# A change to a kernel

A Trainium2 kernel in Tile. Each change is traced through the code before it is run; then its result is given, and at the end why.

## The inputs

From the reference program:

~~~python
D_MODEL = 1024
BATCH = 1
SEQ = 512
DEPTH = 2
GRID_W = 64
CTX_LEN = 256
N_MIXERS = 2
N_LAYERS_A = (DEPTH + N_MIXERS - 1) // N_MIXERS
N_LAYERS_B = DEPTH // N_MIXERS
N_MOD = 6
NORM_EPS = 1e-6
CHUNK = 128
GMLP_WIDTH = 2 * D_MODEL
GMLP_GROUP_CH = 128
GMLP_GROUPS = GMLP_WIDTH // GMLP_GROUP_CH
LN_EPS = 1e-5
RWKV_HEAD = 64
RWKV_HEADS = D_MODEL // RWKV_HEAD
DECAY_LORA = 64
AAA_LORA = 64
GATE_LORA = 160
GN_EPS = 64e-5
N_DIR = 2
N_GROUPS = 4
EXPERTS_PER_GROUP = 8
N_EXPERTS = N_GROUPS * EXPERTS_PER_GROUP
EXPERT_HIDDEN = 512
TOP_K = 2
MOE_BLOCK = 128
HEAD_DIM = 64
BLOCK = 128
A_HEADS = 8
A_KV_HEADS = 2
A_WINDOW = 128
B_HEADS = 8
B_CONFIGS = ((128, 1), (512, 4), (2048, 16))
NUM_BUCKETS = 32
MAX_DISTANCE = 2048
C_HEADS = 16
C_Q_RANK = 256
C_KV_RANK = 128
C_NOPE = 64
C_ROPE = 32
C_V = 64
ROPE_THETA = 10000.0
EPS = 1e-6
A_WIDTH = A_HEADS * HEAD_DIM
A_KV_WIDTH = A_KV_HEADS * HEAD_DIM
B_WIDTH = B_HEADS * HEAD_DIM
AB_WIDTH = A_WIDTH + B_WIDTH
def setup_inputs(seed=0):
    out = dict(first_inputs(seed))
    for name, value in second_inputs(seed + 1).items():
        if name != "x":
            out[name + "_2"] = value
    return out
def setup_inputs(seed=0):
    import zlib
    import numpy as np
    out = dict(_drawn_inputs(seed))
    spreads = {}
    factors = {'ga_b_in': 4.689,
     'ga_ln_g': 3.171,
     'ga_ln_b': 8.0,
     'ga_b_out': 4.057,
     'rw_w1': 6.46,
     'rw_w2': 7.443,
     'rw_a1': 2.755,
     'rw_k_k': 2.849,
     'rw_ln_g': 2.81,
     'rw_ln_b': 8.0,
     'moe_b_grp': 4.407,
     'moe_b_exp': 7.235,
     'norm_w_2': 8.0,
     'ab_sinks_2': 8.0,
     'c_q_norm_2': 8.0,
     'c_kv_norm_2': 8.0,
     'final_norm_2': 2.817}
    for name, (base, spread) in spreads.items():
        noise = np.random.default_rng([zlib.crc32(name.encode()), seed]).standard_normal(out[name].shape)
        drawn = base * np.exp(spread * noise) if base else spread * noise
        out[name] = jnp.asarray(drawn.astype(out[name].dtype))
    for name, factor in factors.items():
        out[name] = (out[name] * factor).astype(out[name].dtype)
    return out
~~~

## The kernel

This version passes the check below. Parts that the changes do not touch are left out, as marked.

~~~python
import math
from contextlib import ExitStack
import numpy as np
import concourse.bass as bass
import concourse.tile as tile
from concourse import mybir
from concourse.masks import make_identity
F32 = mybir.dt.float32
F32R = mybir.dt.float32r
BF = mybir.dt.bfloat16
I32 = mybir.dt.int32
U32 = mybir.dt.uint32
AF = mybir.ActivationFunctionType
OP = mybir.AluOpType
PSUM = bass.MemoryType.PSUM
DRAM = bass.MemoryType.DRAM
P = 128
# ... lines 18 to 21 left out
NE = 32
EPG = 8
RING = (7, 11)
FIXED = 2
HEAVY = (12, 10)
U = 64
# ... lines 28 to 53 left out
def split(nc, x, hi, lo):
    nc.scalar.copy(hi, x)
# ... lines 56 to 86 left out
class W2:
    def __init__(self, K, src, n=4096):
        self.t = []
        nb, raw = K.wn
        for o in range(0, n, 2048):
            m = min(2048, n - o)
            hi, lo = [K.wa.tile([P, 2048], F32R, name=t, tag=t, bufs=nb) for t in ("wh", "wl")]
            for c in range(0, m, RW):
                cs = slice(c, min(c + RW, m))
# ... lines 96 to 103 left out
    nc.tensor.matmul(ps, lhsT=a[0], rhs=b[0], start=start, stop=False, **kw)
    nc.tensor.matmul(ps, lhsT=a[0], rhs=b[1], start=False, stop=False, **kw)
    nc.tensor.matmul(ps, lhsT=a[1], rhs=b[0], start=False, stop=stop, **kw)
# ... lines 107 to 117 left out
class Ada:
# ... lines 119 to 134 left out
    def step(self):
        K, l, s = self.K, self.l, self.s
        nc, A = K.nc, K.A
        r, q = divmod(self.done, 4)
# ... lines 139 to 141 left out
        ps = self.ps
        w = W1(K, A["ada_w"][l, r, q])
        for k in range(2):
            for g in range(4):
                nc.tensor.matmul(ps[32 * g:32 * g + 32, :], lhsT=K.c[:, 2 * q + k, :], rhs=w((k * 4 + g) * 512, 512),
                                 start=(q + k == 0), stop=(q == 3 and k == 1), tile_position=(0, 32 * g))
# ... lines 148 to 181 left out
def bc_row(K, pool, src, n, tag, bufs=None, name=None, q=None):
    t = pool.tile([P, n], F32, name=name or tag, tag=tag, **({"bufs": bufs} if bufs else {}))
    (q or K.nc.scalar).dma_start(t, src)
    return t
def mod_row(K, pool, rows, z, vec, tag, bufs=None):
    r = rows[z:z + 1, vec, :]
    return bc_row(K, pool, bass.AP(tensor=r.tensor, offset=r.offset, ap=[[0, P], [1, D]]), D, tag, bufs)
def mod_rows(K, pool, rows, vec, tag, bufs=None):
    r = rows[0:1, vec, :]
    return bc_row(K, pool, bass.AP(tensor=r.tensor, offset=r.offset, ap=[[0, P], [4 * D, 2], [1, D]]), 2 * D, tag, bufs)
def rms_T(K, pool, pp, x, rs, dst, scale_shift, onv):
# ... lines 193 to 195 left out
    for h in range(2):
        pt = pp.tile([P, 4, P], F32, name="ptr", tag="tr")
# ... lines 198 to 211 left out
def rms_T2(K, pool, pp, x, rs, dst, tt, scale_shift, xn=None):
# ... lines 213 to 216 left out
    for h in range(2):
        pt = pp.tile([P, 4, P], F32, name="ptr", tag="tr")
# ... lines 219 to 227 left out
        ks, ts = slice(4 * h, 4 * h + 4), slice(tt * P, (tt + 1) * P)
        nc.vector.tensor_copy(dst[:, 0, ks, ts], f)
        nc.vector.tensor_tensor(out=dst[:, 1, ks, ts], in0=f, in1=dst[:, 0, ks, ts].bitcast(F32), op=OP.subtract)
class Router:
# ... lines 232 to 239 left out
            t = (pool or s).tile(shape, dt, name=name, **({"bufs": 1} if pool is None else {}))
# ... lines 241 to 290 left out
        nc.tensor.matmul(bank, lhsT=zero, rhs=zero[:, None, :].to_broadcast([P, 4, P]), start=True, stop=False, skip_group_check=True)
# ... lines 292 to 307 left out
    def logits(self, t, p):
        K, nc, nt = self.K, self.K.nc, self.nt
        h2, h2T = self.h[t]
        for h in range(2):
# ... lines 312 to 314 left out
            (nc.vector.tensor_copy if h else nc.scalar.copy)(h2T[:, 4 * h:4 * h + 4, :], pt)
# ... lines 316 to 319 left out
        if t == nt - 2:
            self.choose(slice(0, nt - 1))
        elif t == nt - 1:
            self.choose(slice(nt - 1, nt))
# ... lines 324 to 371 left out
                R = self.s.tile([P, P], mybir.dt.float16, name="R", bufs=2)
                nc.vector.tensor_scalar(R, i128, self.rk[:, k, t], None, op0=OP.is_equal)
                nc.tensor.matmul(self.po, lhsT=self.EC[:, k, t].rearrange("p c e -> p (c e)"), rhs=R, stop=(k == 1 and t == nt - 1), **f)
    def sort(self, p):
# ... lines 376 to 383 left out
        at = new("at", [U, 2 * NE], mybir.dt.float16)
        nc.vector.tensor_scalar(at, self.place_of, rank, None, op0=OP.is_equal)
# ... lines 386 to 400 left out
        sl = spare[:U, :P]
        nc.vector.tensor_copy(sl, slot.to_broadcast([U, P]))
        nc.tensor.matmul(pi[:, 2, :NE], lhsT=sl[:NE], rhs=K.ident[:NE, :NE], start=True, stop=True)
# ... lines 404 to 428 left out
            R = pool.tile([P, P], mybir.dt.float16, name="R", bufs=2)
# ... lines 430 to 436 left out
def gmlp(K, ada, step, xpool):
    nc, tc, A = K.nc, K.tc, K.A
    col, rows = ada.col, ada.rows
    with tc.tile_pool(name="gm", bufs=1) as s, tc.tile_pool(name="gmt", bufs=2) as s2, \
            tc.tile_pool(name="gmp", bufs=4, space=PSUM) as p, tc.tile_pool(name="gmq", bufs=3, space=PSUM) as q:
# ... lines 442 to 446 left out
        with tc.tile_pool(name="gmh", bufs=1) as sh, ExitStack() as eu:
            hT = sh.tile([P, 2, KD, NT * P], F32R, name="hT")
            def hs(k, o, n):
                return [hT[:, i, k, o:o + n] for i in range(2)]
            with tc.tile_pool(name="gmx", bufs=2) as sx:
# ... lines 452 to 463 left out
            for nb in range(4):
# ... lines 465 to 467 left out
                for t in range(NT):
                    ps = p.tile([P, 512], F32, name="ps", tag="mm")
                    for k in range(KD):
                        mm3(nc, ps, hs(k, t * P, P), w(k * 512, 512), k == 0, k == KD - 1)
# ... lines 472 to 485 left out
            for nb in range(4):
# ... lines 487 to 496 left out
                for j in range(4):
                    g = 4 * nb + j
                    uT = su.tile([P, NT * P], F32, name="uT")
                    for (o, n) in ((0, 512), (512, 256)):
                        ps = p.tile([P, 512], F32, name="ps", tag="mm")
                        for k in range(KD):
                            mm3(nc, ps[:, :n], w(k * 512 + j * P, P), hs(k, o, n), k == 0, k == KD - 1)
# ... lines 504 to 518 left out
        with tc.tile_pool(name="gmr", bufs=2) as sr, tc.tile_pool(name="gmo", bufs=2) as so:
            router = Router(K, 0, NT, rows, sr, ada.p.tile([P, 512], F32, name="route", tag="ada_ps"))
            r1 = rows[0:1, GT1, :]
            for nb in range(2):
                bo = bc_row(K, ada.s, ap(A["ga_b_out"], nb * 512, [[0, P], [1, 512]]), 512, "bo")
                w = [W2(K, A["ga_w_out"][nb, h]) for h in range(2)]
                cs = slice(nb * 512, (nb + 1) * 512)
# ... lines 526 to 529 left out
                    ps = p.tile([P, 512], F32, name="ps", tag="mm")
# ... lines 531 to 547 left out
def modulated(K, xpool):
    with K.tc.tile_pool(name="ada", bufs=1) as s, K.tc.tile_pool(name="adap", bufs=1, space=PSUM) as p:
# ... lines 550 to 561 left out
def units_of(heavy):
    two, one = list(range(FIXED, heavy)), list(range(heavy, NE))
    order = list(range(FIXED))
    for i, r in enumerate(one):
        if i * len(two) // len(one) != (i - 1) * len(two) // len(one) or not i:
            order += two[i * len(two) // len(one):i * len(two) // len(one) + 1]
        order.append(r)
    order += [r for r in two if r not in order]
    assert sorted(order) == list(range(NE))
    return [(r, u) for r in order for u in range(2 if r < heavy else 1)]
def moe(K, l, nt, rows, router, gain=None):
# ... lines 573 to 594 left out
    with tc.tile_pool(name="mow", bufs=1) as wb, tc.tile_pool(name="mox", bufs=3) as s2, \
            tc.tile_pool(name="mop", bufs=2, space=PSUM) as p:
# ... lines 597 to 605 left out
        def expert(r):
            if r < FIXED:
                return slice(r, r + 1)
# ... lines 609 to 624 left out
        def unit_in(i):
# ... lines 626 to 629 left out
            for h, copy in enumerate((nc.scalar.copy, nc.vector.tensor_copy)):
                copy(xT[:, h], pt[:, :, h * U:(h + 1) * U])
            return xT
        def unit_mm(xT, w, name):
            ps = p.tile([P, 256], F32, name=name)
            for k in range(KD):
                for h in range(2):
                    pe.matmul(ps[h * U:(h + 1) * U], lhsT=xT[:, k // 4, k % 4, :], rhs=w(k * 512 + h * 256, 256),
                              start=(k == 0), stop=(k == KD - 1), tile_position=(0, h * U))
            return ps
        def unit_hT(h):
# ... lines 641 to 644 left out
            nc.scalar.copy(hT[:, 0], pt[:, 0])
            nc.vector.tensor_copy(hT[:, 1], pt[:, 1])
            return hT
        def unit_out(i, hT, w):
            r, u = units[i]
            ps = p.tile([P, 512], F32, name="pd")
            for k in range(4):
                for h in range(2):
                    pe.matmul(ps[h * U:(h + 1) * U], lhsT=hT[:, k % 2, k // 2 * U:(k // 2 + 1) * U], rhs=w(k * D + h * 512, 512),
                              start=(k == 0), stop=(k == 3), tile_position=(0, h * U))
            yo = s2.tile([P, 512], F32, name="yo")
            if gtu is None:
                nc.scalar.copy(yo, ps)
# ... lines 658 to 683 left out
class Tail:
# ... lines 685 to 693 left out
    def tile(self, t, s, q=None):
        nc, wgt = self.K.nc, self.wgt
        y = self.load(t, s)
        x = self.K.x[:, t, :]
        if self.gt is None:
            for i in range(2):
                nc.vector.scalar_tensor_tensor(x, y[:, i, :], wgt[:, t, i:i + 1], x, op0=OP.mult, op1=OP.add)
            return
        m = s.tile([P, D], F32, name="ym")
        z = 0 if t < NL else D
        if t in TPE:
            self.add(y, m, t, s, q)
        else:
            nc.scalar.activation(m, y[:, 0, :], AF.Copy, scale=wgt[:, t, 0:1])
            nc.vector.scalar_tensor_tensor(m, y[:, 1, :], wgt[:, t, 1:2], m, op0=OP.mult, op1=OP.add)
            nc.vector.tensor_tensor(out=m, in0=m, in1=self.gt[:, z:z + D], op=OP.mult)
        nc.vector.tensor_tensor(out=x, in0=x, in1=m, op=OP.add)
    def add(self, y, m, t, s, q):
# ... lines 712 to 716 left out
        for h in range(2):
            hs = slice(h * 512, h * 512 + 512)
            ps = q.tile([P, 512], F32, name="py")
            for i in range(2):
                nc.tensor.matmul(ps, lhsT=dw[:, i], rhs=y[:, i, hs], start=(i == 0), stop=(i == 1))
            nc.vector.tensor_tensor(out=m[:, hs], in0=ps, in1=self.gt[:, z + hs.start:z + hs.stop], op=OP.mult)
# ... lines 723 to 725 left out
def overflow(K, l, nt, hrow, ybuf, router, gt):
# ... lines 727 to 733 left out
    with tc.If(some > 0):
        with tc.tile_pool(name="ovt", bufs=2) as s2, tc.tile_pool(name="ovp", bufs=1, space=PSUM) as p:
# ... lines 736 to 750 left out
        with tc.For_i(0, NE, 1) as e:
            with tc.tile_pool(name="ovn", bufs=1) as s1:
# ... lines 753 to 755 left out
                with tc.For_i(0, n, 1) as j:
                    with tc.tile_pool(name="ovx", bufs=1) as s2, tc.tile_pool(name="ovq", bufs=2, space=PSUM) as p:
# ... lines 758 to 779 left out
def expert_in(K, s2, p, xb):
    nc = K.nc
    xT = s2.tile([P, KD, P], F32, name="xT")
    for h in range(2):
# ... lines 784 to 787 left out
        nc.scalar.copy(xT[:, 4 * h:4 * h + 4, :], pt)
    return xT
def expert_mm(K, p, xT, w, name):
    ps = p.tile([P, 512], F32, name=name)
    for k in range(KD):
        K.nc.tensor.matmul(ps, lhsT=xT[:, k, :], rhs=w(k * 512, 512), start=(k == 0), stop=(k == KD - 1))
# ... lines 794 to 800 left out
def expert_hT(K, s2, p, hg):
# ... lines 802 to 806 left out
    nc.scalar.copy(hT, pt)
    return hT
def expert_out(K, s2, p, hT, w):
    nc = K.nc
    yo = s2.tile([P, D], F32, name="yo")
    for h in range(2):
# ... lines 813 to 815 left out
        hs = slice(h * 512, h * 512 + 512)
        (nc.vector.tensor_copy if h else nc.scalar.copy)(yo[:, hs], pd)
    return yo
C = 64
NCH = 12
# ... lines 821 to 824 left out
def rwkv_project(K, col, per, right, pp, finish, finished, kD, kkD, vD):
# ... lines 826 to 830 left out
    with tc.tile_pool(name="r1", bufs=1) as sh, ExitStack() as es:
        hT = sh.tile([P, KD, T], F32, name="hT")
        with tc.tile_pool(name="rq", bufs=2, space=PSUM) as q, tc.tile_pool(name="r0", bufs=2) as s2:
# ... lines 834 to 873 left out
        def halves(k, j, n):
            o = mix(shifted(k), k, j, n)
            t_ = xsp.tile([P, 2, T], F32R, name="xs")
            nc.scalar.copy(t_[:, 0, :n], o[:, :n])
# ... lines 878 to 883 left out
        p = K.rp = pp.enter_context(tc.tile_pool(name="rp", bufs=6, space=PSUM))
# ... lines 885 to 895 left out
        for c4 in range(2):
# ... lines 897 to 899 left out
            ps = [p.tile([P, 512], F32, name="ps", tag="mm") for j in range(4)]
            pr = [p.tile([P, 512], F32, name="ps", tag="mm") for j in range(2)]
# ... lines 902 to 913 left out
            for j in range(4):
                c = 4 * c4 + j
                o = s4.tile([P, T], F32, name="ko")
                nc.scalar.copy(o[:, :512], ps[j])
# ... lines 918 to 929 left out
        for nb in range(2):
# ... lines 931 to 933 left out
            ps = [p.tile([P, 512], F32, name="ps", tag="mm") for t in range(NT)]
# ... lines 935 to 939 left out
            for t in range(NT):
                vo = s4.tile([P, T], F32, name="vo", tag="ko")[:, :512]
                (nc.vector.tensor_copy if t % 2 else nc.scalar.copy)(vo, ps[t])
                nc.scalar.dma_start(vD[t * P:(t + 1) * P, nb * 512:(nb + 1) * 512], vo)
        with tc.tile_pool(name="r3", bufs=1) as s3:
# ... lines 945 to 951 left out
            pw, pa, pg, pg2, pr = [p.tile([P, 512], F32, name="ps", tag="mm") for i in range(5)]
            nc.tensor.matmul(pr, lhsT=zero[:, :P], rhs=zero, start=True, stop=False, skip_group_check=True)
            for k in range(KD):
                xx = shifted(k)
                f = dict(start=(k == 0), stop=(k == KD - 1))
                for i, (ps, w, j) in enumerate(((pw, w1, 1), (pa, a1, 4))):
# ... lines 958 to 970 left out
            nc.vector.tensor_copy(la[:, :512], pa)
            nc.vector.tensor_copy(la[:, 512:], pr[:, 256:])
            for i, x in enumerate((lw, la)):
                hi = s3.tile([P, T], F32R, name=f"lhi{i}", tag="g1" if i else "lhi")
                nc.vector.tensor_copy(hi, x)
                nc.scalar.copy(lx[:C, i, 0, :], hi[:C].bitcast(F32))
                nc.vector.tensor_copy(lx[:C, i, 1, :], hi[C:].bitcast(F32))
                nc.vector.tensor_tensor(out=x, in0=x, in1=hi.bitcast(F32), op=OP.subtract)
                nc.scalar.copy(lx[C:, i, 0, :], x[:C])
                nc.vector.tensor_copy(lx[C:, i, 1, :], x[C:])
    return lx, sg, xr
def head_sel(K, s, name):
    t = s.tile([P, 2], F32, name=name, bufs=1)
    K.nc.vector.memset(t, 0.0)
    for h in range(2):
        K.nc.vector.memset(t[h * C:(h + 1) * C, h:h + 1], 1.0)
    return t
def rwkv_r(K, xr, sg, rD, gD):
    nc, tc, A = K.nc, K.tc, K.A
    so = K.was.enter_context(tc.tile_pool(name="ro", bufs=2, side="right"))
    for c4 in range(2):
        w = W2(K, A["rw_wr"][c4])
        ps = [K.rp.tile([P, 512], F32, name="ps", tag="mm") for j in range(4)]
        for k in range(KD):
            for j in range(4):
                mm3(nc, ps[j], w(k * 512 + j * P, P), [xr[k][:, i, :NL * P] for i in range(2)], k == 0, k == KD - 1)
        for j in range(4):
            o = so.tile([P, NL * P], F32, name="ro")
            (nc.vector.tensor_copy if j % 2 else nc.scalar.copy)(o, ps[j])
            nc.scalar.dma_start(rD[4 * c4 + j], o)
    for c in range(KD):
        g2 = so.tile([P, 2, P], F32, name="g2")
        nc.sync.dma_start(g2[:, 0, :], A["rw_g2"][:P, c * P:(c + 1) * P])
        nc.sync.dma_start(g2[:32, 1, :], A["rw_g2"][P:, c * P:(c + 1) * P])
        ps = K.rp.tile([P, 512], F32, name="ps", tag="mm")
        nc.tensor.matmul(ps, lhsT=g2[:, 0, :], rhs=sg[:, 0, :], start=True, stop=False)
        nc.tensor.matmul(ps, lhsT=g2[:32, 1, :], rhs=sg[:32, 1, :], start=False, stop=True)
        o = so.tile([P, NL * P], F32, name="ro")
        nc.scalar.copy(o, ps)
        nc.sync.dma_start(gD[c], o)
def two(a, b):
    return bass.AP(tensor=a.tensor, offset=a.offset, ap=[list(a.ap[0]), [b.offset - a.offset, 2], *[list(d) for d in a.ap[1:]]])
def rwkv_scan(K, lx, sg, xr, right, pp, rD, kD, kkD, vD, gD, ygD):
    nc, tc, A = K.nc, K.tc, K.A
    T = NT * P
    TL = NL * P
    with tc.tile_pool(name="sc0", bufs=1) as s0, tc.tile_pool(name="sc1", bufs=1) as s1, ExitStack() as es:
        R = Ctx()
        R.s1, R.s4, R.q, R.tq, R.nq = s1, s1, K.rp, ("pn", "pn"), 2
        R.pe = nc.tensor
        R.tags = dict(MT="ta", MO="kkh")
        R.lx, R.rD, R.kD, R.kkD, R.vD, R.gD, R.ygD = lx, rD, kD, kkD, vD, gD, ygD
        ii = s1.tile([P, C], F32, name="ii", tag="kkh")
        nc.gpsimd.iota(ii, pattern=[[1, C]], base=0, channel_multiplier=0, allow_small_or_imprecise_dtypes=True)
        pc = s1.tile([P, 1], F32, name="pc", tag="km")
        for h in range(2):
            nc.gpsimd.iota(pc[h * C:(h + 1) * C], pattern=[[0, 1]], base=0, channel_multiplier=1,
                           allow_small_or_imprecise_dtypes=True)
        R.id2 = s0.tile([P, C], F32, name="id2")
        nc.vector.tensor_scalar(R.id2, ii, pc, None, op0=OP.is_equal)
        pr = s1.tile([P, 1], F32, name="pr", tag="L")
        nc.vector.tensor_scalar(pr, pc, -1.0, C - 1.0, op0=OP.mult, op1=OP.add)
        R.mR = s0.tile([P, 2, C], F32, name="mR")
        R.mL = s0.tile([P, 2, C], F32, name="mL")
        nc.vector.tensor_scalar(R.mL[:, 0], ii, pc, None, op0=OP.is_lt)
        nc.vector.tensor_scalar(R.mL[:, 1], ii, pr, None, op0=OP.is_gt)
        nc.vector.tensor_scalar(R.mR[:, 0], ii, pc, None, op0=OP.is_ge)
        nc.vector.tensor_scalar(R.mR[:C, 1], ii[:C], pr[:C], None, op0=OP.is_le)
        nc.vector.tensor_scalar(R.mR[C:, 1], ii[C:], pc[C:], None, op0=OP.is_le)
        R.smask = s0.tile([P, T], BF, name="smask")
        nc.vector.memset(R.smask, 1.0)
        nc.vector.memset(R.smask.rearrange("p (c t) -> p c t", t=C)[:, :, 0], 0.0)
        R.hsel = head_sel(K, s0, "hsel")
        R.half = s0.tile([P, 6, KD], F32, name="half_c")
        cols = K.rcols
        nc.vector.tensor_scalar(R.half[:, 0:4, :], cols[:, W0C:W0C + 4, :], 0.5, None, op0=OP.mult)
        nc.vector.tensor_scalar(R.half[:, 4, :], cols[:, KAC, :], 0.5, None, op0=OP.mult)
        nc.vector.tensor_scalar(R.half[:, 5, :], cols[:, KAC, :], -0.5, 1.0, op0=OP.mult, op1=OP.add)
        R.RI, R.BK, R.AD, R.XF, R.Zx = [], [], [], [], []
        zc = s0.tile([P, 1], F32, name="zc")
        nc.vector.memset(zc, 0.0)
        def clear(t, e):
            f = t.rearrange("p a b c d -> p (a b c d)" if len(t.shape) == 5 else "p a b c -> p (a b c)")
            if e is nc.scalar:
                e.copy(f, zc.to_broadcast([P, f.shape[1]]))
            else:
                e.memset(f, 0.0)
        def operands(s, i, e):
# ... lines 1059 to 1066 stand in the diff
            R.XF.append(t)
        def results(s, i):
            t = s.tile([P, 16, 2, C], F32, name=f"RI{i}")
            clear(t, nc.scalar)
            R.RI.append(t)
            t = s.tile([P, 2, 2, P], F32, name=f"Zx{i}")
            nc.vector.memset(t[C:, :, :, :C], 0.0)
            nc.vector.tensor_copy(t[C:, :, :, C:].rearrange("p a b c -> p (a b) c"), R.id2[C:, None, :].to_broadcast([C, 4, C]))
            R.Zx.append(t)
        operands(s0, 0, nc.gpsimd)
        S = scan_decay(K, R, 0)
        scan_scaled(K, R, 0, S)
        rwkv_r(K, xr, sg, rD, gD)
        K.was.close()
        right.close()
        pp.close()
        s0 = es.enter_context(tc.tile_pool(name="sc4", bufs=1))
        R.s4, R.tags = s0, {}
        R.s2 = es.enter_context(tc.tile_pool(name="sc2", bufs=2))
        R.s3 = es.enter_context(tc.tile_pool(name="sc3", bufs=2))
        R.q = es.enter_context(tc.tile_pool(name="scq", bufs=1, space=PSUM))
        R.tq, R.nq = ("pp", "pq"), 1
        R.p = es.enter_context(tc.tile_pool(name="scp", bufs=1, space=PSUM))
        results(s0, 0)
        scan_r(K, R, 0, S)
        for f in (solve, solve_v, solve_x):
            f(K, R, 0, S)
        operands(s0, 1, nc.scalar)
        results(s0, 1)
        ch = Chain(K, R)
        R.pe = ch.pe
        A = max(d for _, d in STAGES)
        ch.begin(0, S)
        SS = {0: S}
        todo = [(-A, 0, scan_decay, 1)]
        for c in range(KD - 1):
            n = c * NCH
            for i, (at, f) in enumerate(((-2, scan_scaled), (-1, solve), (1, scan_r), (8, solve_v), (9, solve_x))):
                todo.append((n + at if c else max(at, 0), i + 1, f, c + 1))
            if c + 2 < KD:
                todo.append((n + 3, 9, scan_decay, c + 2))
            todo.append((n + NCH + 2, 0, scan_finish, c))
        todo.sort(key=lambda a: a[:2])
        for g in range(-A, KD * NCH):
            c, i = divmod(g, NCH)
            while todo and todo[0][0] <= g:
                _, _, f, k = todo.pop(0)
                if f is scan_decay:
                    SS[k] = f(K, R, k)
                else:
                    f(K, R, k, SS[k])
            if i == NCH - A and 0 <= c and c + 1 < KD:
                ch.begin(c + 1, SS[c + 1])
            ch.period(g)
        scan_finish(K, R, KD - 1, SS[KD - 1])
def scan_decay(K, R, c):
    nc, A = K.nc, K.A
    s1, p = R.s1, R.q
    T = NT * P
    def ch(ap_):
        return ap_.rearrange("p (c t) -> p c t", t=C)
    kT = s1.tile([P, T], F32, name="kT")
    nc.scalar.dma_start(kT, R.kD[c])
    w2 = s1.tile([P, 2, 2, P], F32, name="w2c")
    wh = s1.tile([P, 2, 2, P], F32R, name="w2h")
    wl = s1.tile([P, 2, 2, P], F32R, name="w2l")
    for i, nm in enumerate(("rw_w2", "rw_a2")):
        for h in range(2):
            nc.scalar.dma_start(w2[h * C:(h + 1) * C, i], ap(A[nm], c * P, [[D, C], [C * D, 2], [1, P]]))
    split(nc, w2, wh, wl)
    kkh = s1.tile([P, T], F32, name="kkh")
    nc.scalar.dma_start(kkh, R.kkD[c])
    S = Ctx()
    S.kkh = kkh
    S.km = km = s1.tile([P, 2, T], F32, name="km")
    S.L = L = s1.tile([P, 2, T], F32, name="L")
    S.Wt = Wt = s1.tile([P, 2, T], F32, name="Wt")
    S.ta = ta = s1.tile([P, 2, T], F32, name="ta")
    for z in range(2):
        tw = s1.tile([P, T], F32, name="tw")
        for i, t_ in enumerate((tw, ta[:, z])):
            for (a, n) in ((0, 512), (512, 256)):
                ps = p.tile([P, 512], F32, name="pp", tag=R.tq[0], bufs=2)
                nc.tensor.matmul(ps[:, :n], lhsT=wh[:, i, z, :], rhs=R.lx[:, i, z, a:a + n], start=True, stop=False)
                nc.tensor.matmul(ps[:, :n], lhsT=wl[:, i, z, :], rhs=R.lx[:, i, z, a:a + n], start=False, stop=True)
                b = R.half[:, 2 * i + z, c:c + 1]
                nc.scalar.activation(t_[:, a:a + n], ps[:, :n], AF.Tanh, bias=b, scale=0.5)
        rv = (lambda t_: t_) if z == 0 else (lambda t_: t_[:, ::-1])
        nc.vector.tensor_scalar(tw, tw, EH, EH, op0=OP.mult, op1=OP.add)
        nc.vector.tensor_tensor_scan(rv(L[:, z]), R.smask, rv(tw), 0.0, OP.mult, OP.add)
        nc.scalar.activation(Wt[:, z], L[:, z], AF.Exp)
        nc.scalar.activation(L[:, z], L[:, z], AF.Exp, scale=-1.0)
        nc.scalar.activation(km[:, z], ta[:, z], AF.Identity, scale=R.half[:, 4, c:c + 1], bias=R.half[:, 5, c:c + 1])
        nc.vector.tensor_tensor(out=km[:, z], in0=km[:, z], in1=kT, op=OP.mult)
        nc.vector.scalar_tensor_tensor(ta[:, z], ta[:, z], 1.0, kkh, op0=OP.add, op1=OP.mult)
    return S
def scan_scaled(K, R, c, S):
    nc = K.nc
    s1, p, L, Wt, ta, km, kkh = R.s1, R.q, S.L, S.Wt, S.ta, S.km, S.kkh
    def ch(ap_):
        return ap_.rearrange("p (c t) -> p c t", t=C)
    S.BKI, S.AD = R.BK[c % 2], R.AD[c % 2]
    S.BK = BK = S.BKI[:, 1:, :].rearrange("p (z c o) t -> p z c o t", z=2, o=2)
    AD = S.AD
    S.WL = s1.tile([C, 2, NCH, 2], F32, name="WL", bufs=2)
    for z in range(2):
# ... lines 1173 to 1183 stand in the diff
    S.MO = MO = R.s4.tile([P, 2 * NCH, 32], F32, name="MO", tag=R.tags.get("MO", "MO"))
# ... lines 1185 to 1196 stand in the diff
    nc = K.nc
    s1, s2, p = R.s4, R.s2, R.q
    TL = NL * P
    S.RH = RH = R.RI[c % 2].rearrange("p (z c) h t -> p z c h t", z=2)
    rT = s1.tile([P, TL], F32, name="rT")
    nc.scalar.dma_start(rT, R.rD[c])
    for z in range(2):
        for h in range(2):
            hs = slice(h * C, (h + 1) * C)
            nc.vector.tensor_tensor(out=RH[hs, z, :, h, :], in0=rT.rearrange("p (c t) -> p c t", t=C)[hs],
                                    in1=S.Wt[:, z].rearrange("p (c t) -> p c t", t=C)[hs, :8, :], op=OP.mult)
    bsum = S.km[:, 0, :TL]
    nc.vector.tensor_tensor(out=bsum, in0=S.km[:, 0, :TL], in1=S.km[:, 1, :TL], op=OP.add)
    nc.vector.scalar_tensor_tensor(bsum, rT, K.rcols[:, RKC, c:c + 1], bsum, op0=OP.mult, op1=OP.mult)
    pb = p.tile([P, 512], F32, name="pb", tag=R.tq[1], bufs=R.nq)
    for t in range(NL):
        nc.tensor.matmul(pb[:, 2 * t:2 * t + 2], lhsT=bsum[:, t * P:(t + 1) * P], rhs=R.hsel, start=True, stop=True)
    S.bon = s2.tile([P, NL, 2], F32, name="bon")
    nc.vector.tensor_copy(S.bon, pb[:, :8].rearrange("p (t h) -> p t h", h=2))
def solve(K, R, c, S):
    nc, s1 = K.nc, R.s1
    S.XF = XF = R.XF[c % 2]
    def flat(t_):
        return t_.rearrange("p a b -> p (a b)")
    M = s1.tile([P, 32, 32], F32, name="Mx", tag="MX")
    nc.vector.transpose(M.rearrange("p s t -> p t s"), S.MT)
    X = s1.tile([P, 32, 32], F32, name="Xx")
    nc.gpsimd.memset(flat(X), 0.0)
    nc.gpsimd.memset(flat(X)[:, 0:1024:33], 1.0)
    for u in range(31):
        n, m = u + 1, 31 - u
        tmp = s1.tile([P, 256], F32, name="sol")
        tv = tmp[:, :n * m].rearrange("p (a b) -> p a b", b=m)
        nc.vector.tensor_tensor(out=tv, in0=X[:, :n, u:u + 1].to_broadcast([P, n, m]),
                                in1=M[:, u:u + 1, u + 1:].to_broadcast([P, n, m]), op=OP.mult)
        nc.vector.tensor_tensor(out=X[:, :n, u + 1:], in0=X[:, :n, u + 1:], in1=tv, op=OP.add)
    XL = R.s4.tile([P, 32, 32], F32, name="XL")
    XR = R.s4.tile([P, 32, 32], F32, name="XR")
    nc.vector.transpose(flat(XR), flat(X))
    nc.vector.transpose(XL, X.rearrange("p r t -> p t r"))
    S.XL, S.XR = XL, XR
    XLh = XL[:, :, :2 * NCH].rearrange("p t (c h) -> p h c t", h=2)
    for z in range(2):
        for h in range(2):
            for g in range(2):
                (nc.vector.tensor_copy if z else nc.scalar.copy)(XF[q(2 * h + g), z, :, q(2 * h + g)], XLh[q(2 * z + g), h])
def q(b):
    return slice(32 * b, 32 * b + 32)
def products(K, R, name, lhs, rhs, out):
    nh = NCH // 2
    for b in range(2):
        ps = R.q.tile([P, nh, 2, 32], F32, name=name, tag=R.tq[1 - b], bufs=2 if b else R.nq)
        for i in range(nh):
            j = b * nh + i
            for z in range(2):
                R.pe.matmul(ps[z * C:(z + 1) * C, i], lhsT=lhs(z, j), rhs=rhs(z, j), start=True, stop=True)
        for z in range(2):
            for h in range(2):
                K.nc.scalar.copy(out(z, h, slice(b * nh, (b + 1) * nh)), ps[q(2 * z + h), :, h, :])
def pair(t_, z, j):
    return t_[q(z), :, 2 * j:2 * j + 2].rearrange("p t h -> p h t")
def solve_v(K, R, c, S):
    S.V = V = R.s4.tile([P, NCH, 2, 32], F32, name="Vs")
    products(K, R, "pv", lambda z, j: S.MO[q(2 * z), 2 * j:2 * j + 2].rearrange("p h t -> p (h t)"), lambda z, j: pair(S.XR, 2 * z, j),
             lambda z, h, js: V[q(2 * z + 1), js, h])
def solve_x(K, R, c, S):
    products(K, R, "px", lambda z, j: S.V[q(2 * z + 1), j].rearrange("p h t -> p (h t)"), lambda z, j: pair(S.XL, 2 * z + 1, j),
             lambda z, h, js: S.XF[q(2 * h), z, js, q(2 * h + 1)])
STAGES = (("py", 0), ("pg", 1), ("pa", 3), ("ps", 2), ("pz", 2))
class Ordered:
    def __init__(self, tc, e, token="chain"):
        self.tc, self.e, self.token = tc, e, token
    def __getattr__(self, name):
        f = getattr(self.e, name)
        def g(*a, **kw):
            r = f(*a, **kw)
            self.tc.stamp_issue_order_token(getattr(r, "ins", r), self.token)
            return r
        return g
class Chain:
    def __init__(self, K, R):
        self.K, self.R = K, R
        nc, tc = K.nc, K.tc
        self.pe = Ordered(tc, nc.tensor)
        self.S, self.ch = {}, {}
    def at(self, g):
        c, i = divmod(g, NCH)
        ch = self.ch.setdefault(g, Ctx())
        ch.S, ch.i, ch.lat, ch.g = self.S[c], i, i >= 4, g
        ch.nq = P if ch.lat else C
        ch.sl = ((i + 8) % NCH, NCH - 1 - i)
        ch.vs = (i % SVN, SVN - 1 - i % SVN)
        return ch
    def new_sv(self, c, k):
        nc = self.K.nc
        v0 = self.R.vD[0:1, c * P:(c + 1) * P]
        t_ = self.R.s3.tile([P, 2, SVN, P], F32, name="SV", bufs=2)
        for z, j in ((0, (SVN * k + 8) % NCH), (1, NCH - SVN - SVN * k)):
            nc.sync.dma_start(t_[C:, z], bass.AP(tensor=v0.tensor, offset=v0.offset + j * C * D, ap=[[D, C], [C * D, SVN], [1, P]]))
        return t_
    def apart(self, i, others):
        for o in others:
            self.K.tc.declare_no_dep(i.ins, o.ins, reason="other quadrants of the bank")
    def begin(self, c, S):
        nc = self.K.nc
        self.S[c] = S
        S.Y = self.R.s2.tile([P, NL, P], F32, name="Y", bufs=2)
        S.SV = self.new_sv(c, 0)
        nc.gpsimd.memset(S.SV[:C, 0, 0], 0.0)
        nc.gpsimd.memset(S.SV[:C, 1, SVN - 1], 0.0)
    def pa(self, ch):
# ... lines 1308 to 1315 stand in the diff
    def ps(self, ch):
        R, S, lat = self.R, ch.S, ch.lat
        ps = R.p.tile([P, 2, 2, 2, C], F32, name="pS")
        for z in range(2):
            bk = S.BK[:, z, ch.sl[z]].rearrange("p o t -> p (o t)")
            self.pe.transpose(ps[:, z, 0].rearrange("p h t -> p (h t)"), bk, self.K.ident)
            if lat:
                self.pe.matmul(ps[:, z, 1], lhsT=bk, rhs=S.RH[:, z, ch.sl[z]], start=True, stop=True)
        ch.SCB = R.s3.tile([P, 2, 2, 2, C], F32, name="SCB")
        self.K.nc.scalar.copy(ch.SCB[:, :, 0], ps[:, :, 0])
        if lat:
            self.K.nc.vector.tensor_tensor(out=ch.SCB[:, :, 1], in0=ps[:, :, 1],
                                   in1=R.mR[:, :, None, :].to_broadcast([P, 2, 2, C]), op=OP.mult)
    def pz(self, ch):
        R, S = self.R, ch.S
        pz = R.p.tile([P, 2, P], F32, name="pz")
        for z in range(2):
            self.pe.matmul(pz[:, z, :], lhsT=S.XF[:, z, ch.sl[z], :], rhs=ch.SC2[:, z, :], start=True, stop=True)
        ch.Zx = R.Zx[ch.g % 2]
        for h in range(2):
            self.K.nc.scalar.copy(ch.Zx[:C, h], pz[h * C:(h + 1) * C])
    def pg(self, ch):
        R, S, lat, nq = self.R, ch.S, ch.lat, ch.nq
        pg = R.p.tile([P, 2, 2, P], F32, name="pG")
        f = dict(skip_group_check=True)
        for h in range(2):
            for z in range(2):
                self.pe.matmul(pg[:, h, z, :nq], lhsT=ch.Zx[:, h, z, :], rhs=ch.SCB[:, z, :2 if lat else 1, h, :],
                               start=(h == 0 and z == 0), stop=False, **f)
        self.pe.matmul(pg[:C, :, :, :C], lhsT=R.id2, rhs=self.K.ident.rearrange("p (h t) -> p h t", h=2)[:, :, None, :].to_broadcast([P, 2, 2, C]),
                       start=False, stop=True, **f)
        if lat:
            self.pe.matmul(pg[:C, :, :, C:].rearrange("p h z t -> p z h t"), lhsT=R.id2, rhs=two(S.RH[:, 0, ch.sl[0]], S.RH[:, 1, ch.sl[1]]),
                           start=False, stop=True, **f)
        ch.G = R.s3.tile([P, 2, 2, P], F32, name="G")
        self.K.nc.scalar.copy(ch.G[:, :, :, :nq], pg[:, :, :, :nq])
    def py(self, ch):
        R, S, nq, sl, vs, i = self.R, ch.S, ch.nq, ch.sl, ch.vs, ch.i
        py = R.p.tile([P, 2, P], F32, name="pY")
        SV = S.SV
        for z in range(2):
            for h in range(2):
                self.pe.matmul(py[:nq, z, h * C:(h + 1) * C], lhsT=ch.G[:, h, z, :nq],
                               rhs=SV[:, z, vs[z], h * C:(h + 1) * C], start=True, stop=True)
        if i + 1 < NCH:
            if i % SVN == SVN - 1:
                SV = S.SV = self.new_sv(ch.g // NCH, i // SVN + 1)
            d = [self.K.nc.vector.tensor_tensor(out=two(SV[:C, 0, (i + 1) % SVN], SV[:C, 1, SVN - 1 - (i + 1) % SVN]).rearrange("p z (h d) -> p z h d", d=C),
                                   in0=py[:C].rearrange("p z (h d) -> p z h d", d=C),
                                   in1=two(S.WL[:, 0, sl[0]], S.WL[:, 1, sl[1]])[:, :, :, None].to_broadcast([C, 2, 2, C]), op=OP.mult)]
        else:
            d = []
        if ch.lat:
            for z in range(2):
                j = sl[z]
                o = S.Y[(j % 2) * C:(j % 2 + 1) * C, j // 2, :]
                if (z == 0) == (j < 4):
                    self.apart(self.K.nc.scalar.copy(o, py[C:, z, :]), d)
                else:
                    self.K.nc.vector.tensor_tensor(out=o, in0=py[C:, z, :], in1=o, op=OP.add)
    def period(self, g):
        for st, d in STAGES:
            if 0 <= g + d < KD * NCH:
                getattr(self, st)(self.at(g + d))
def scan_finish(K, R, c, S):
    nc, A = K.nc, K.A
    s2, p, Y = R.s2, R.p, S.Y
    TL = NL * P
    lng = bc_row(K, s2, ap(A["rw_ln_g"], c * P, [[0, P], [1, P]]), P, "lngr", 1)
    lnb = bc_row(K, s2, ap(A["rw_ln_b"], c * P, [[0, P], [1, P]]), P, "lnbr", 1)
    vt = s2.tile([P, NL, P], F32, name="vt", bufs=1)
    v0 = R.vD[0:1, c * P:(c + 1) * P]
    nc.sync.dma_start(vt, bass.AP(tensor=v0.tensor, offset=v0.offset, ap=[[D, P], [P * D, NL], [1, P]]))
    Yh = Y.rearrange("p t (h d) -> p (t h) d", d=C)
    mu = s2.tile([P, 8], F32, name="mu")
    X = mybir.AxisListType.X
    nc.vector.tensor_reduce(out=mu, in_=Yh, axis=X, op=OP.add)
    nc.vector.tensor_scalar(mu, mu, 1.0 / C, None, op0=OP.mult)
    nc.vector.tensor_tensor(out=Yh, in0=Yh, in1=mu[:, :, None].to_broadcast([P, 8, C]), op=OP.subtract)
    ysq = s2.tile([P, 8, C], F32, name="ysq", tag="yg", bufs=1)
# ... lines 1396 to 1408 left out
    pt = R.q.tile([P, NL, P], F32, name="pyt", tag=R.tq[1], bufs=R.nq)
# ... lines 1410 to 1413 left out
def rwkv_out(K, xp, xD, ygD, rows):
    nc, tc, A = K.nc, K.tc, K.A
    with tc.tile_pool(name="wo1", bufs=1) as s, tc.tile_pool(name="wo2", bufs=3) as s2, \
            tc.tile_pool(name="wor", bufs=2, space=PSUM) as pr, tc.tile_pool(name="wop", bufs=4, space=PSUM) as p:
# ... lines 1418 to 1428 left out
        def add(ps, t, nb):
            cs = slice(nb * 512, (nb + 1) * 512)
# ... lines 1431 to 1433 left out
        ps = [p.tile([P, 512], F32, name="ps", tag="mm") for t in range(NL)]
# ... lines 1435 to 1441 left out
            ps = p.tile([P, 512], F32, name="ps", tag="mm")
# ... lines 1443 to 1451 left out
def rwkv(K, col, rows, tail, xpool, xp_next):
# ... lines 1453 to 1469 left out
    with tc.tile_pool(name="rper", bufs=1) as per, ExitStack() as right, ExitStack() as pp:
# ... lines 1471 to 1474 left out
        lx, sg, xr = rwkv_project(K, col, per, right, pp, finish, finished, kD, kkD, vD)
        rwkv_scan(K, lx, sg, xr, right, pp, rD, kD, kkD, vD, gD, ygD)
# ... lines 1477 to 1505 left out
def tail_hT(K, R, s, tail):
    nc, A = K.nc, K.A
    hT = s.tile([P, 2, KD, NL * P], F32R, name="hT")
    R.hs = lambda k, o, n: [hT[:, i, k, o:o + n] for i in range(2)]
    R.vb = [s.tile([P, NL, 512], F32, name=f"vb{i}") for i in range(2)]
# ... lines 1511 to 1513 left out
    with K.tc.tile_pool(name="nh", bufs=2) as s2, K.tc.tile_pool(name="nhp", bufs=2, space=PSUM) as q:
        for t in range(NL):
# ... lines 1516 to 1528 left out
            ts = slice(t * P, (t + 1) * P)
# ... lines 1530 to 1540 left out
            ps = q.tile([P, 512], F32, name="ps", tag="mm")
            for k in range(KD):
                mm3(nc, ps, R.hs(k, t * P, P), w(k * 512, 512), k == 0, k == KD - 1)
# ... lines 1544 to 1548 left out
    nc.scalar.dma_start(R.vb[1], bass.AP(tensor=v0.tensor, offset=v0.offset, ap=[[4 * 512, P], [512, 4], [1, 512]]))
    tail.close()
def norm_hT(K, s, gcol):
    tc = K.tc
    hT = s.tile([P, 2, KD, NL * P], F32R, name="hT")
    with tc.tile_pool(name="nh", bufs=2, side="right") as s2, tc.tile_pool(name="nhp", bufs=2, space=PSUM, side="right") as q:
# ... lines 1555 to 1559 left out
    def hs(k, o, n):
        return [hT[:, i, k, o:o + n] for i in range(2)]
    return hs
def early(K, p):
    nc, tc, A = K.nc, K.tc, K.A
    K.csD = K.dram.tile([P, NL, 2, 16], F32, name="csD")
    with tc.tile_pool(name="an", bufs=1, side="right") as sa:
# ... lines 1567 to 1570 left out
    with tc.tile_pool(name="bb", bufs=1, side="right") as b1:
# ... lines 1572 to 1588 left out
def swa(K, tail):
# ... lines 1590 to 1592 left out
    with tc.tile_pool(name="sw", bufs=1) as s:
        snk = bc_row(K, s, ap(A["ab_sinks"], 0, [[0, P], [1, 8]]), 8, "snk")
        oT = s.tile([P, KD, TL], F32, name="oT")
        with tc.tile_pool(name="sh", bufs=1) as sh:
# ... lines 1597 to 1603 left out
            with tc.tile_pool(name="s2", bufs=2) as s2, tc.tile_pool(name="sp", bufs=2, space=PSUM) as p:
# ... lines 1605 to 1612 left out
        with tc.tile_pool(name="so", bufs=1) as so, tc.tile_pool(name="op", bufs=4, space=PSUM) as p:
# ... lines 1614 to 1616 left out
def projT(K, R, w, o, n):
    ps = R.p.tile([P, 512], F32, name="ps", tag="mm")
    for k in range(KD):
        mm3(K.nc, ps, w(k * n + o, P), R.hs(k, 0, NL * P), k == 0, k == KD - 1)
    return ps
def swa_keys(K, ps, dst):
    nc = K.nc
    for h in range(2):
        x = ps[h * C:(h + 1) * C]
        for u in range(2):
            d = dst[u * C:(u + 1) * C, h]
            nc.scalar.copy(d[:, 0], x)
            nc.vector.tensor_tensor(out=d[:, 1], in0=x, in1=d[:, 0].bitcast(F32), op=OP.subtract)
def swa_kv(K, R):
# ... lines 1631 to 1634 left out
    nc.scalar.copy(vT, projT(K, R, w, P, 256))
# ... lines 1636 to 1642 left out
    S = Ctx()
    B = j >= 4
    if B or j % 2 == 0:
        R.wq = W2(K, A["ab_w_q"][j - 2 if B else j // 2], 2048)
# ... lines 1647 to 1654 left out
    ps = projT(K, R, w, 0 if B else j % 2 * P, 256)
# ... lines 1656 to 1660 left out
    S.e = e = s.tile([P, 3, 2, 4, P], F32, name="e")
# ... lines 1662 to 1665 left out
        ps = p.tile([P, 2, 256], F32, name="pss", tag="s")
# ... lines 1667 to 1692 left out
    S.wt = wt = s.tile([P, nu, 2], F32, name="wt", tag="wtB" if B else "wtA")
# ... lines 1694 to 1725 left out
def swa_out(K, R, j, S):
# ... lines 1727 to 1730 left out
        R.wz = W2(K, K.A["ab_w_z"][j // 2], 2048)
    ps = projT(K, R, R.wz, j % 2 * P, 256)
    nc.scalar.activation(z, ps, AF.Tanh, scale=0.5)
    nc.vector.scalar_tensor_tensor(z, z, 1.0, ps, op0=OP.add, op1=OP.mult)
# ... lines 1735 to 1738 left out
    for u in range(8 if B else 4):
# ... lines 1740 to 1751 left out
        (nc.vector.tensor_copy if n % 2 else nc.scalar.copy)(PT[:, :2 * nk], pt[:, :2 * nk])
# ... lines 1753 to 1765 left out
def out_proj(K, p, oT, w_):
    nc = K.nc
    for nb in range(2):
        w = W2(K, w_[nb])
        cs = slice(nb * 512, (nb + 1) * 512)
        for t in range(NL):
            ps = p.tile([P, 512], F32, name="ps", tag="mm")
# ... lines 1773 to 1806 left out
def mla(K):
    nc, tc, A = K.nc, K.tc, K.A
    TL = NL * P
    with tc.tile_pool(name="ml", bufs=1) as s:
        R = Ctx()
        R.s = s
        R.zs = s.tile([P, KD, TL], F32, name="zs")
        R.kp = s.tile([96, TL], F32, name="kp")
        R.mk = s.tile([P, TL], F32, name="mk")
# ... lines 1816 to 1820 left out
        R.qn = s.tile([P, 3], F32, name="qn")
        nc.scalar.dma_start(R.qn, A["c_norm_col"])
        R.cT = s.tile([P, 2, 3, TL], F32R, name="cT", tag="e", bufs=2)
        with tc.tile_pool(name="m1", bufs=1, side="right") as s1:
            mla_in(K, R, norm_hT(K, s1, K.gc[:, 1]))
        with tc.tile_pool(name="m4", bufs=1) as s1:
# ... lines 1827 to 1830 left out
            with tc.tile_pool(name="a2", bufs=2) as s2, tc.tile_pool(name="ap", bufs=2, space=PSUM) as p:
# ... lines 1832 to 1836 left out
        with tc.tile_pool(name="so", bufs=1) as so, tc.tile_pool(name="zp", bufs=4, space=PSUM) as p:
# ... lines 1838 to 1840 left out
def mla_in(K, R, hs):
    nc, tc, A = K.nc, K.tc, K.A
    with tc.tile_pool(name="m2", bufs=2) as s2, \
            tc.tile_pool(name="mp", bufs=4, space=PSUM) as p, tc.tile_pool(name="mq", bufs=2, space=PSUM) as q:
        w = W2(K, A["c_w_in0"])
        for t in range(NL):
            ps = p.tile([P, 512], F32, name="ps", tag="mm")
            for k in range(KD):
                mm3(nc, ps[:, :416], hs(k, t * P, P), w(k * 512, 416), k == 0, k == KD - 1)
# ... lines 1850 to 1863 left out
            ts = slice(t * P, (t + 1) * P)
# ... lines 1865 to 1870 left out
        for zb in range(2):
            w = W2(K, A["c_w_z"][zb])
            for j in range(4):
                ps = p.tile([P, 512], F32, name="ps", tag="mm")
                for k in range(KD):
                    mm3(nc, ps, w(k * 512 + j * P, P), hs(k, 0, NL * P), k == 0, k == KD - 1)
                nc.scalar.activation(R.zs[:, 4 * zb + j, :], ps, AF.Silu)
def mla_qkv(K, R):
# ... lines 1879 to 1883 left out
    with tc.tile_pool(name="m3", bufs=1) as s2, \
            tc.tile_pool(name="mp2", bufs=4, space=PSUM) as p, tc.tile_pool(name="mq2", bufs=2, space=PSUM) as q:
# ... lines 1886 to 1888 left out
        for h in range(0, 16, 4):
            (nc.vector.tensor_copy if h % 8 else nc.scalar.copy)(k96[64:96, h:h + 4, :], R.kp[64:96, None, :].to_broadcast([32, 4, TL]))
        for t in range(NL):
            ts = slice(t * P, (t + 1) * P)
            qt = qts[:, t % 2]
            for nb in range(3):
                ps = p.tile([P, 512], F32, name="ps", tag="mm")
                for k in range(2):
                    mm3(nc, ps, c2(k, ts), wq[k](nb * 512, 512), k == 0, k == 1)
                (nc.vector.tensor_copy if nb % 2 else nc.scalar.copy)(qt[:, nb * 512:(nb + 1) * 512], ps)
# ... lines 1899 to 1901 left out
            for h2 in range(2 * t, 2 * t + 2):
                ps = p.tile([P, 512], F32, name="ps", tag="mm")
                mm3(nc, ps, wk(h2 * P, P), c2(2, slice(0, TL)), True, True)
                nc.vector.tensor_copy(k96[:C, 2 * h2, :], ps[:C])
                nc.scalar.copy(k96[:C, 2 * h2 + 1, :], ps[C:])
            for nb in range(2):
                ps = p.tile([P, 512], F32, name="ps", tag="mm")
                mm3(nc, ps, c2(2, ts), wk(D + nb * 512, 512), True, True)
                nc.scalar.copy(v[:, t, nb * 512:(nb + 1) * 512], ps)
            for g in range(4):
# ... lines 1912 to 1915 left out
                (nc.vector.tensor_copy if g % 2 else nc.scalar.copy)(q96[:, 4 * g:4 * g + 4, ts], pt[:96])
# ... lines 1917 to 1940 left out
def mla_out(K, R, s2, p, j, e):
# ... lines 1942 to 1944 left out
    for b in range(NL):
        for i0 in range(0, b + 1, 2):
# ... lines 1947 to 1954 left out
            (nc.vector.tensor_copy if n % 2 else nc.scalar.copy)(PT[:, :2 * ni], pt[:, :2 * ni])
# ... lines 1956 to 1961 left out
def final_norm(K):
    with K.tc.tile_pool(name="fn", bufs=2) as s2:
# ... lines 1964 to 1974 left out
    I = {k: np.asarray(v) for k, v in I.items()}
# ... lines 1976 to 2063 left out
~~~

## The check

Each version is built for the chip and then run in the instruction-level simulator with its race detector on. The run must end, and the outputs must be finite and agree with the reference within bounds. A version can fail by a data race, a semaphore race, a deadlock, NaN or inf, wrong values, a read of memory that it has not written, or a refusal by the build. The simulator fills memory that was never written with NaN and refuses most reads of bytes that still belong to an earlier tile. Tile gives a tile its slot at its first write; tiles of one tag take their slots in the order in which the code first writes them, while other ready work may be reordered; a deadlock over slots is found when the kernel is built.

## Change 1, to the kernel above

~~~diff
--- before.py
+++ after.py
@@ -1059,8 +1059,7 @@
             t = s.tile([P, 1 + 2 * NCH * 2, C], F32, name=f"BK{i}")
             nc.scalar.copy(t[:, 0, :], R.id2)
             R.BK.append(t)
-            t = s.tile([P, 2, NCH, 2, C], F32, name=f"AD{i}")
-            clear(t, e)
+            t = s.tile([P, 2, NCH, C], F32, name=f"AD{i}")
             R.AD.append(t)
             t = s.tile([P, 2, NCH, P], F32, name=f"XF{i}")
             clear(t, e)
@@ -1173,11 +1172,10 @@
         rv = (lambda t_: t_) if z == 0 else (lambda t_: t_[:, :, ::-1])
         kc, wc, iw = rv(ch(kkh)), rv(ch(Wt[:, z])), ch(L[:, z])
         nc.vector.scalar_tensor_tensor(BK[:, z, :, 0, :], rv(ch(ta[:, z])), -2.0, rv(iw), op0=OP.mult, op1=OP.mult)
+        nc.vector.tensor_tensor(out=AD[:, z, :, 1:], in0=kc[:, :, 1:], in1=wc[:, :, :C - 1], op=OP.mult)
+        nc.scalar.copy(AD[:, z, :, 0], kc[:, :, 0])
         for h in range(2):
-            hs = slice(h * C, (h + 1) * C)
-            nc.vector.tensor_tensor(out=AD[hs, z, :, h, 1:], in0=kc[hs, :, 1:], in1=wc[hs, :, :C - 1], op=OP.mult)
-            nc.scalar.copy(AD[hs, z, :, h, 0], kc[hs, :, 0])
-            nc.scalar.copy(S.WL[:, z, :, h], wc[hs, :, C - 1])
+            nc.scalar.copy(S.WL[:, z, :, h], wc[h * C:(h + 1) * C, :, C - 1])
         nc.vector.tensor_tensor(out=BK[:, z, :, 1, :], in0=ch(km[:, z]), in1=iw, op=OP.mult)
     S.MT = MT = R.s4.tile([P, 32, 32], F32, name="MT", tag=R.tags.get("MT", "MT"))
     nc.gpsimd.memset(MT[:, :, 2 * NCH:], 0.0)
@@ -1185,12 +1183,14 @@
     for a in range(0, NCH, 4):
         ps = p.tile([P, 4, 2, C], F32, name="pp", tag=R.tq[0], bufs=2)
         for i in range(4):
-            for b in range(4):
-                z, g = divmod(b, 2)
-                t = AD[:, z, a + i]
-                t = two(t[:, :, 32 * g:32 * g + 32], t[:, :, 32 - 32 * g:64 - 32 * g]).rearrange("p g h t -> p h g t")
-                nc.tensor.matmul(ps[32 * b:32 * b + 32, i], lhsT=BK[:, z, a + i, 0, 32 * g:32 * g + 32], rhs=t,
-                                 start=True, stop=True, tile_position=(0, 32 * b))
+            for h in range(2):
+                hs = slice(h * C, (h + 1) * C)
+                for b in range(4):
+                    z, g = divmod(b, 2)
+                    t = AD[hs, z, a + i]
+                    t = two(t[:, 32 * g:32 * g + 32], t[:, 32 - 32 * g:64 - 32 * g])
+                    nc.tensor.matmul(ps[32 * b:32 * b + 32, i, h].rearrange("p (g t) -> p g t", g=2), lhsT=BK[hs, z, a + i, 0, 32 * g:32 * g + 32], rhs=t,
+                                     start=True, stop=True, tile_position=(h * C, 32 * b))
         nc.scalar.copy(MT[:, :, 2 * a:2 * a + 8].rearrange("p t b -> p b t"), ps[:, :, :, :32].rearrange("p c h t -> p (c h) t"))
         nc.scalar.copy(MO[:, 2 * a:2 * a + 8], ps[:, :, :, 32:].rearrange("p c h t -> p (c h) t"))
 def scan_r(K, R, c, S):
@@ -1308,8 +1308,10 @@
         R, S = self.R, ch.S
         pa = R.p.tile([P, 2, P], F32, name="pA")
         for z in range(2):
-            self.pe.matmul(pa[:, z, :], lhsT=S.AD[:, z, ch.sl[z]].rearrange("p h t -> p (h t)"),
-                           rhs=two(S.BKI[:, 0, :], S.BK[:, z, ch.sl[z], 1, :]), start=True, stop=True)
+            for h in range(2):
+                hs = slice(h * C, (h + 1) * C)
+                self.pe.matmul(pa[hs, z, :], lhsT=S.AD[hs, z, ch.sl[z]],
+                               rhs=two(S.BKI[hs, 0, :], S.BK[hs, z, ch.sl[z], 1, :]), start=True, stop=True, tile_position=(h * C, h * C))
         ch.SC2 = R.s3.tile([P, 2, P], F32, name="SC2")
         self.K.nc.scalar.copy(ch.SC2[:, :, :C], pa[:, :, :C])
         self.K.nc.vector.tensor_tensor(out=ch.SC2[:, :, C:], in0=pa[:, :, C:], in1=R.mL, op=OP.mult)
~~~

### Trace

1. The diff, hunk by hunk.
- Hunk 1 (`operands`): `AD{i}` goes from [P, 2, NCH, 2, C] to [P, 2, NCH, C]; its `clear(t, e)` is removed.
- Hunk 2 (`scan_scaled`): AD is written by one VectorE multiply (columns 1:) and one ScalarE copy (column 0) over all 128 partitions; the `S.WL` copy keeps its operands.
- Hunk 3 (`scan_scaled`): the PSUM tile `pp` [P, 4, 2, C], tag `R.tq[0]`, bufs=2, now gets 8 matmuls per i with K=64 at `tile_position=(h * C, 32 * b)`, output `ps[32b:32b+32, i, h]`.
- Hunk 4 (`Chain.pa`): `pA` [P, 2, P] gets 4 matmuls with K=64, M=64 at `(h * C, h * C)`, output `pa[hs, z, :]`.

2. Hunk 1. AD shrinks from 2·12·2·64·4 = 12288 to 6144 bytes a partition, so space only falls. Are all bytes written without the clear? For each z, `AD[:, z, :, 1:]` covers columns 1..63 and `AD[:, z, :, 0]` column 0, partitions 0..127, chunks 0..11. Both readers come after `scan_scaled` for that c: its own matmuls, and `pa` through `S.AD = R.AD[c % 2]`. The removed block was a GpSimd memset for i=0 and a ScalarE copy from `zc` for i=1; with it go the write-after-write waits of the first AD writers. `zc` is still read by the XF and RI clears. Every byte read has a writer.

3. Hunk 2. `kc[:, :, 1:]` and `wc[:, :, :C - 1]` are [128, 12, 63], the same as the output; both SBUF inputs start at partition 0, so the same quadrant. The value at partition p is the value the old code put in block h = p // 64. The VectorE neighbours are the two writes of `BK[:, z, :, 0, :]` and `BK[:, z, :, 1, :]`, which touch other tiles. `wc[h * C:(h + 1) * C, :, C - 1]` is the old `wc[hs, :, C - 1]` spelled out. Shapes and values agree.

4. Hunk 3, arithmetic. Old: K=128 with a block-diagonal rhs, so column block h summed only over partitions 64h..64h+63, the rest being zeros. New: the sum runs over `hs` directly. `two(...)` for g=0 has step +32 (columns 0..31, then 32..63); for g=1 it starts at 32 with step −32 (32..63, then 0..31). That is the old order h, g, t, written to `ps[.., i, h]` as (g t). lhsT `BK[hs, z, a+i, 0, 32g:32g+32]` is [64, 32], rhs [64, 2, 32], output [32, 2, 32]. The row position 64h equals the operands' start partition and the column position 32b equals the output's start, as the Trainium skill, "TensorE: Matmul & The Clock Gate", requires. Each matmul has `start=True, stop=True`, so clearing the written-bits of the bank harms no open group. The two ScalarE copies read `ps[:, :, :, :32]` and `ps[:, :, :, 32:]`; 4·2·4 matmuls cover all of it. The numbers would match.

5. Hunk 3, banks. `ps` holds 4·2·64·4 = 2048 bytes a partition: exactly one bank. First trip, c=0, a=0, i=0:
- h=0: b=0..3 write quadrants 0..3, bytes 0..255, from PE rows 0..63.
- h=1: b=0..3 write quadrants 0..3, bytes 256..511, from PE rows 64..127.
- i=1, h=0: bytes 512..767 from rows 0..63 again.
Middle trip a=4, i=2: bytes 1024..1279 from row tile 0, 1280..1535 from row tile 64. Last trip a=8, i=3, h=1: bytes 1792..2047. In the old code every matmul here sat at row position 0 and the four b differed only in column tile.

6. Suspicion: do matmul (h=0, b) and matmul (h=1, b) collide? They are different row tiles of one tiling mode (64×32), and they write the same bank and the same quadrant b, with 64 fp32 columns each. The Trainium skill, "PSUM — Partial Sum Buffer", states that column tiles may share a bank but different row tiles may not access one bank at the same time, that software has to synchronise them, that disjoint addresses in one bank × quadrant still collide, and that two such TensorE writes raised the collision error from 4 columns up. Is there anything that separates them? The tensor-engine page cited in step 4 gives matmuls program order in start and end, but has matmuls in distinct row groups running concurrently, a few ns apart, so that order does not exclude overlap. Tile gives two TensorE instructions queue order only, and it names writes from different row tiles into one bank as the case it does not make safe. The bytes are disjoint. The loop holds eight `nc.tensor.matmul` calls back to back on one tile, no reader between h=0 and h=1, no separate tile per h. The pair is an unordered access to one PSUM bank, first met in `scan_scaled(K, R, 0, S)`, before `rwkv_r`.

7. Does the passing code hold the same pattern? `products` takes lhs from `q(2 * z)`, row tiles 0 and 64, into one tile `ps`, but its outputs are `ps[z * C:(z + 1) * C, i]`: row tile 0 writes quadrants 0-1, row tile 64 quadrants 2-3. That pattern is apart by quadrant; hunk 3 is not, since both h write `ps[32 * b:32 * b + 32, ...]`. It does not clear the finding of step 6.

8. Hunk 4. `pA` is 2·128·4 = 1024 bytes, one bank. For g=0: z=0, sl=8; z=1, sl=11. lhsT `S.AD[hs, z, sl]` is [64, 64]; rhs is [64, 2, 64], identity block then `BK[hs, z, sl, 1, :]`; output `pa[hs, z, :]` is [64, 128]. Old output partition (h, t) summed over partitions of head h only; the new one is equal. Position (64h, 64h) matches the start partitions. h=0 writes quadrants 0-1 from rows 0..63, h=1 quadrants 2-3 from rows 64..127: different row tiles in one bank, but never in one quadrant, which is the unit of the measured collision. All four blocks are written before the ScalarE copy of `pa[:, :, :C]` and the VectorE multiply on `pa[:, :, C:]`, which Tile serialises as two engines on one bank. The weaker concern, and later in time.

9. Pool tags, bufs and the number of tiles per tag are unchanged (`pp` three per c, `pA` one per period), so no new wait over slots arises.

10. Weighing. Coverage, shapes, positions and values close in steps 2, 3, 4 and 8. The fault is step 6: row tiles 0 and 64 write the same bank and quadrant with nothing between them, on every schedule, at the first call of `scan_scaled`. Hunk 4 could only add a later report if banks are judged whole. The forecast is a PSUM bank conflict reported as a data race; a refusal at build for the same pair, or a pass if the detector accepts queue order, are the lesser outcomes.

Verdict before the run: it fails with a data race (chance of passing: 14 in 100).

### Result

The version failed with a data race.

~~~text
PsumBankConflict: PSUM bank conflict (core 0): PE WRITE(pp_10034) and the earlier PE WRITE(pp_10034) both use PSUM bank 6, partitions 64-95, and nothing orders them: the earlier instruction is PE instruction #5434 and engine PE is only synchronized with PE instructions through #5410. PSUM collision: two Tensor Engine matmuls from different row tiles (stationary operands at SBUF partitions 0 and 64, tiling mode 64x32) write the same PSUM bank quadrant (partitions 64-95 and 64-95) without ordering. The PE array runs different row tiles of one tiling mode concurrently; on trn2 this is NRT error 1004 (PSUM_COLLISION) at 4 or more fp32 columns per matmul and silently wrong sums at 1-2 columns.
Prior Instruction I-10037 :  PE Matmult wait:S[DVE_49]>=1016 out=[dt.float32@pp_10034_set+32768:[[512, 32], [1, 64]]] in=[dt.float32@AD0_9950_set+768:[[1536, 64], [1, 64]], dt.float32@BK0_9948_set+1600:[[3136, 64], [1, 32]]] start_tensor_calc=True stop_tensor_calc=True tile_size=(64, 32) tile_position=(0, 64) 
Current Instruction I-10041 :  PE Matmult out=[dt.float32@pp_10034_set+32832:[[512, 32], [1, 64]]] in=[dt.float32@AD0_9950_set+99072:[[1536, 64], [1, 64]], dt.float32@BK0_9948_set+202304:[[3136, 64], [1, 32]]] start_tensor_calc=True stop_tensor_calc=True tile_size=(64, 32) tile_position=(64, 64) 
~~~

## Trying a fix

Step 6 found this: I-10037 and I-10041 are its pair `h=0`, `h=1` at `b=2`, `i=0` (rows 0 and 64, bank 6, partitions 64-95). The repair must supply a separate PSUM tile per `h`; `pa` already separates its row tiles by quadrant.

~~~diff
--- before.py
+++ after.py
@@ -1182,16 +1182,16 @@
     S.MO = MO = R.s4.tile([P, 2 * NCH, 32], F32, name="MO", tag=R.tags.get("MO", "MO"))
     for a in range(0, NCH, 4):
-        ps = p.tile([P, 4, 2, C], F32, name="pp", tag=R.tq[0], bufs=2)
-        for i in range(4):
-            for h in range(2):
-                hs = slice(h * C, (h + 1) * C)
+        for h in range(2):
+            hs = slice(h * C, (h + 1) * C)
+            ps = p.tile([P, 4, C], F32, name="pp", tag=R.tq[0], bufs=2)
+            for i in range(4):
                 for b in range(4):
                     z, g = divmod(b, 2)
                     t = AD[hs, z, a + i]
                     t = two(t[:, 32 * g:32 * g + 32], t[:, 32 - 32 * g:64 - 32 * g])
-                    nc.tensor.matmul(ps[32 * b:32 * b + 32, i, h].rearrange("p (g t) -> p g t", g=2), lhsT=BK[hs, z, a + i, 0, 32 * g:32 * g + 32], rhs=t,
+                    nc.tensor.matmul(ps[32 * b:32 * b + 32, i].rearrange("p (g t) -> p g t", g=2), lhsT=BK[hs, z, a + i, 0, 32 * g:32 * g + 32], rhs=t,
                                      start=True, stop=True, tile_position=(h * C, 32 * b))
-        nc.scalar.copy(MT[:, :, 2 * a:2 * a + 8].rearrange("p t b -> p b t"), ps[:, :, :, :32].rearrange("p c h t -> p (c h) t"))
-        nc.scalar.copy(MO[:, 2 * a:2 * a + 8], ps[:, :, :, 32:].rearrange("p c h t -> p (c h) t"))
+            nc.scalar.copy(MT[:, :, 2 * a + h:2 * a + 8:2].rearrange("p t b -> p b t"), ps[:, :, :32])
+            nc.scalar.copy(MO[:, 2 * a + h:2 * a + 8:2], ps[:, :, 32:])
 def scan_r(K, R, c, S):
     nc = K.nc
~~~

Each `ps` now belongs to one `h`, so one row tile writes its bank, and reuse of a slot waits for both ScalarE copies. Tiles per call rise from three to six, but each is drained before the next needs more than the two existing slots; bank count stays eight. The stepped slices each name four chunks of one head, filling the old order. The remaining risk is `pa`, hidden until now, whose quadrants match the accepted pattern of `products`. Chance of passing: 88 in 100.

The patched version passed the check.

The detector accepts one tile per `h`, and two live tiles never share a bank, so the patch cures the fault; a chip was not run. It gives up the merged copies (six ScalarE copies per call become twelve), and the two slots now hold the tiles of one `a` where they held those of two. "must supply a separate PSUM tile per `h`" is too strong, as ordering the row tiles would also do. `pa` passes unmended; no run tested a hunk alone.

## Why change 1 failed

The rule, from the Trainium skill, "PSUM — Partial Sum Buffer": TensorE writes from different row tiles of one tiling mode into one bank × quadrant need synchronisation, even at disjoint columns. On a chip this would raise error 1004 (not run). Before the change, K=128 operands starting at partition 0 protected these lines: one row tile, with the heads kept apart by zeroed AD blocks.

The trace in hindsight. Step 6 decided it.

Step 7, "`products` takes lhs from `q(2 * z)`, row tiles 0 and 64", holds for `solve_v` only; `solve_x` passes `q(2 * z + 1)`, start partitions 32 and 96. The outputs stay apart by quadrant.

Step 9, "`pp` three per c", counts `scan_scaled` alone: `scan_decay` makes 2·2·2 = 8 more under that name and tag, so 11 by name in the failing version. The patched version makes 14, still with two slots.

The failing run settles that the build accepts the pair and the detector rejects queue order. Step 8's doubt closes for the checker, since the patched version keeps those matmuls.

To carry over. When matmuls run from different row tiles, as after a K=128 matmul is split into two of K=64, list the bank and 32-partition quadrant that each row tile writes; unless something orders them, writes to one bank × quadrant can collide even at disjoint columns, and TensorE queue order does not separate them.
